# A change to a kernel

A Trainium2 kernel in raw Bass. Each change is traced through the code before it is run; then its result is given, and at the end why.

## The inputs

From the reference program:

~~~python
D_MODEL = 1024
BATCH = 1
SEQ = 512
DEPTH = 2
GRID_W = 64
CTX_LEN = 256
N_Q_HEADS = 8
N_KV_HEADS = 2
GROUP = N_Q_HEADS // N_KV_HEADS
HEAD_DIM = 64
ATTN_WIDTH = N_Q_HEADS * HEAD_DIM
KV_WIDTH = N_KV_HEADS * HEAD_DIM
CONV_WIDTH = D_MODEL - ATTN_WIDTH
IN_WIDTH = ATTN_WIDTH + 2 * KV_WIDTH + 2 * CONV_WIDTH
CONV_KERNEL = 31
CONV_PAD = CONV_KERNEL // 2
WINDOW = 128
BLOCK_Q = 128
SPAN = BLOCK_Q + 2 * WINDOW
D_FF = -(-8 * D_MODEL // (3 * 256)) * 256
ROPE_BASE = 10000.0
ROPE_HALF = HEAD_DIM // 2
ROPE_FREQS = HEAD_DIM // 4
EPS = 1e-6
NEG_INF = -1e30
SCALE = HEAD_DIM ** -0.5
kernel_name = "hybrid_swa_conformer_dit"
_drawn_inputs = setup_inputs
def setup_inputs(seed: int = 0) -> dict:
    key = jax.random.key(seed)
    ks = jax.random.split(key, 20)
    f32 = jnp.float32
    nrm = lambda k, shape, s: jax.random.normal(k, shape, f32) * s
    return {
        "x": nrm(ks[0], (BATCH, SEQ, D_MODEL), 1.0),
        "c": nrm(ks[1], (BATCH, D_MODEL), 1.0),
        "ctx": nrm(ks[2], (BATCH, CTX_LEN, D_MODEL), 1.0),
        "c_ctx": nrm(ks[3], (D_MODEL,), 1.0),
        "w_ada": nrm(ks[4], (DEPTH, D_MODEL, 6 * D_MODEL), D_MODEL ** -0.5),
        "b_ada": nrm(ks[5], (DEPTH, 6 * D_MODEL), 0.02),
        "g_mix": 1.0 + nrm(ks[6], (DEPTH, D_MODEL), 0.05),
        "w_in": nrm(ks[7], (DEPTH, D_MODEL, IN_WIDTH), D_MODEL ** -0.5),
        "attn_sink": nrm(ks[8], (DEPTH, N_Q_HEADS), 1.0),
        "w_dw": nrm(ks[9], (DEPTH, CONV_KERNEL, CONV_WIDTH), CONV_KERNEL ** -0.5),
        "b_dw": nrm(ks[10], (DEPTH, CONV_WIDTH), 0.02),
        "ln_g": 1.0 + nrm(ks[11], (DEPTH, CONV_WIDTH), 0.05),
        "ln_b": nrm(ks[12], (DEPTH, CONV_WIDTH), 0.02),
        "g_attn_out": 1.0 + nrm(ks[13], (DEPTH, ATTN_WIDTH), 0.05),
        "g_conv_out": 1.0 + nrm(ks[14], (DEPTH, CONV_WIDTH), 0.05),
        "w_out": nrm(ks[15], (DEPTH, D_MODEL, D_MODEL), D_MODEL ** -0.5),
        "g_ffn": 1.0 + nrm(ks[16], (DEPTH, D_MODEL), 0.05),
        "w_gate_up": nrm(ks[17], (DEPTH, D_MODEL, 2 * D_FF), D_MODEL ** -0.5),
        "w_down": nrm(ks[18], (DEPTH, D_FF, D_MODEL), D_FF ** -0.5),
        "g_final": 1.0 + nrm(ks[19], (D_MODEL,), 0.05),
    }
def setup_inputs(seed=0):
    import zlib
    import numpy as np
    out = dict(_drawn_inputs(seed))
    spreads = {}
    factors = {'attn_sink': 8.0, 'b_dw': 3.931, 'ln_b': 5.275}
    for name, (base, spread) in spreads.items():
        noise = np.random.default_rng([zlib.crc32(name.encode()), seed]).standard_normal(out[name].shape)
        drawn = base * np.exp(spread * noise) if base else spread * noise
        out[name] = __import__('jax').numpy.asarray(drawn.astype(out[name].dtype))
    for name, factor in factors.items():
        out[name] = (out[name] * factor).astype(out[name].dtype)
    return out
~~~

## The kernel

This version passes the check below. Parts that the changes do not touch are left out, as marked.

~~~python
import math
from contextlib import ExitStack
import numpy as np
import concourse.bass as bass
from concourse import mybir
F32, F32R, BF16 = mybir.dt.float32, mybir.dt.float32r, mybir.dt.bfloat16
ALU, ACT, AX = mybir.AluOpType, mybir.ActivationFunctionType, mybir.AxisListType
P = 128
D = 1024
DT = D // P
DEPTH = 2
N, L = 512, 256
T = N + L
TB, NB, LB = T // P, N // P, L // P
HEADS, KV, HD = 8, 2, 64
GRP = HEADS // KV
AW = HEADS * HD
CW = D - AW
CT = CW // P
# ... lines 20 to 28 left out
SCALE = HD ** -0.5
# ... lines 30 to 51 left out
FIRST, USES = {}, {}
# ... lines 53 to 61 left out
MASK_AT = [(1, 1, 2), (0, 0, 2), (0, 0, 2), (0, 0, 1)]
# ... lines 63 to 79 left out
def hybrid_backbone(nc, xT, params, w_ada, w_conv, w_mix, w_out, w_gu, w_dn0, w_dn1, w_dn2,
                    rope, ident_in, masks_in, out):
    with ExitStack() as ctx:
        def sb(name, shape, dt=F32):
            return ctx.enter_context(nc.sbuf_tensor(name, shape, dt))
        def sem(name):
            return ctx.enter_context(nc.semaphore(name))
# ... lines 87 to 97 left out
        sq = [sb(f"sq{j}", [P, T]) for j in range(2)]
        tmp = [sb(f"tmp{j}", [P, T]) for j in range(2)]
        act_out = sb("act_out", [P, T])
        rs = sb("inv_root", [P, T])
        shifted = sb("shift_product", [P, 2, 2])
# ... lines 103 to 108 stand in the diff
        gain = sb("gain", [P, DEPTH, 2, DT, 2])
        cond = sb("cond", [P, DT, 32])
        cosT = sb("cosT", [P, N])
        sinT = sb("sinT", [P, N])
        ident = sb("ident", [P, P])
# ... lines 114 to 118 left out
        per_tok = sb("per_tok", [P, 2, TB])
# ... lines 120 to 127 left out
        with ExitStack() as h_scope:
            hH = h_scope.enter_context(nc.sbuf_tensor("h_high", [P, DT, HW], F32R))
            hL = h_scope.enter_context(nc.sbuf_tensor("h_low", [P, DT, HW], F32R))
            with ExitStack() as s:
                z = s.enter_context(nc.sbuf_tensor("z_padded", [P, CT, ZW], F32))
                cv = s.enter_context(nc.sbuf_tensor("conv", [P, CT, T], F32))
                K2 = s.enter_context(nc.sbuf_tensor("k_stacked", [P, KV, 2, T], F32R))
                Q2 = s.enter_context(nc.sbuf_tensor("q_stacked", [P, HEADS, T], F32R))
            with ExitStack() as s:
                conv_high = s.enter_context(nc.sbuf_tensor("conv_high", [P, CT, ZW], F32R))
                conv_low = s.enter_context(nc.sbuf_tensor("conv_low", [P, CT, T], F32R))
                s.enter_context(nc.sbuf_tensor("gap_k_stacked", [P, KV * 2 * T], F32))
                attn_high = s.enter_context(nc.sbuf_tensor("attn_high", [P, CT, T], F32R))
                attn_low = s.enter_context(nc.sbuf_tensor("attn_low", [P, CT, T], F32R))
            with ExitStack() as s:
                s.enter_context(nc.sbuf_tensor("gap_z_conv", [P, CT * (ZW + T)], F32))
                s.enter_context(nc.sbuf_tensor("gap_k", [P, KV * 2 * T + HEADS * T - 2 * SH * RW], F32))
# ... lines 145 to 147 left out
            with ExitStack() as s:
                s.enter_context(nc.sbuf_tensor("gap_conv", [P, CT * (ZW + T)], F32))
                ada_in_u = s.enter_context(nc.sbuf_tensor("ada_in_u", [P, AGW], F32))
            with ExitStack() as s:
                s.enter_context(nc.sbuf_tensor("gap_ff", [P, 2 * max(CHUNKS) * T], F32))
# ... lines 153 to 156 left out
        with ExitStack() as s:
            prob = s.enter_context(nc.sbuf_tensor("prob", [P, 3, 5 * P], F32))
            V = s.enter_context(nc.sbuf_tensor("v_tokens", [P, TB, KV * HD], F32))
            s.enter_context(nc.sbuf_tensor("gap", [P, CT * HW - 5 * P * 3 - TB * KV * HD], F32))
            aT = s.enter_context(nc.sbuf_tensor("attn_out", [P, CT, T], F32))
            s.enter_context(nc.sbuf_tensor("gap2", [P, CT * (HW - T)], F32))
            PT = s.enter_context(nc.sbuf_tensor("probT", [P, 2, 5, GRP, P], F32))
        bank = ctx.enter_context(nc.psum_tensor("banks", [P, 8, 512], F32))
        wide = bank[:].rearrange("p b n -> p (b n)")
        ADA, SMALL, BC, PTB = 4, 5, 6, 4
# ... lines 167 to 180 left out
        slot_free = [sem(f"slot_read_out{j}") for j in range(2)]
# ... lines 182 to 186 left out
        diag_ok, bc_ok = sem("diagonal_ready"), sem("stat_broadcast_done")
        sq_ok, sq_used = sem("square_ready"), sem("square_added")
        high_ok, h_ok, rs_ok = sem("h_high_ready"), sem("h_tile_ready"), sem("inv_root_ready")
# ... lines 190 to 198 left out
        pt_ps, pt_ok = sem("prob_transposed"), sem("probT_ready")
        pv_ok, a_ok = sem("pv_done"), sem("attn_group_ready")
        dev_ok = sem("conv_deviation_squared")
        ln_d, ln_y, ln_s = sem("conv_centred"), sem("conv_scaled"), sem("conv_silu_done")
# ... lines 203 to 207 left out
        def col(name, i, layer=0):
            o = (layer * LAYER_COLS if name not in ("g_final", "cond") else 0) + OFF[name] + i
            return par[:, o:o + 1]
        def streams(context):
            return [(0, N, 0)] + ([(N, T, 1)] if context else [])
# ... lines 213 to 226 left out
        STATS = [(l, s) for l in range(DEPTH) for s in ("n1", "mean", "var", "cn", "an", "n2")] + [(DEPTH, "n1")]
        sum_index = {s: i for i, s in enumerate([s for s in STATS if s[1] in ("n1", "an", "n2")])}
        conv_sum_index = {s: i for i, s in enumerate([s for s in STATS if s[1] in ("mean", "var", "cn")])}
        stat_index = {s: i for i, s in enumerate(STATS)}
# ... lines 231 to 243 left out
        group_index = {g: i for i, g in enumerate(groups)}
        ADA_IN = {(0, "u"): 1, (0, "qkv"): 2, (0, "gu0"): 3, (0, "gu1"): 4, (0, "dn1"): 5}
        ON_PE = ("u", "qkv")
        SUM_IN, TURN_IN = {(0, "dn0"): 3, (0, "dn1"): 4, (0, "gu2"): 5}, {(0, "qkv"): 1}
# ... lines 248 to 251 left out
        def ada_units(layer, name, block):
            if (layer, name) not in ADA_IN:
                return []
            blocks = 2 * PAIRS_OF[name]
            at = (0, 1, 1, 2, 2, 3, 3, 4) if name == "qkv" else [blocks // DT * k for k in range(DT)]
# ... lines 257 to 263 stand in the diff
                place = k % 2
                uses[place] += 1
                second = {ADA_IN[0, "u"]: ada_in_u[:], ADA_IN[0, "qkv"]: ada_in_qkv}.get(g, ada_in_ff[:])
                tile = second if place else ada_raw[:]
                ADA_PLACES[g, k] = (tile, ada_in[place], 16 * uses[place], last_use[place])
                last_use[place] = (ada_mm, g * DT + k + 1) if g < 3 else (ada_read, units_before((g, k)) + 1)
        for k in range(DT):
            ADA_PLACES[0, k] = (ada_first[k][:] if k < DT - 1 else ada_raw[:], first_in[k], 16, None)
        CONV_AFTER = {("u", 6): 1, ("u", 7): 2, ("qkv", 0): 3}
        block = ctx.enter_context(nc.Block())
        @block.sync
        def _(sp):
# ... lines 276 to 287 left out
            sp.dma_start(ident[:], ident_in).then_inc(const_in, 16)
# ... lines 289 to 322 left out
            for k in range(DT):
                sp.wait_ge(y_ok, k + 1)
                sp.dma_start(out[k], x[:, k, 0:N]).then_inc(y_out, 16)
            sp.wait_ge(y_out, 16 * DT)
        @block.tensor
        def _(pe):
# ... lines 329 to 344 left out
            def ada_turn(g):
                pe.wait_ge(ada_rowed, g + 1)
                for j in range(4):
                    last = nc.tensor.transpose(bank[:, SMALL, P * j:P * j + P], ada_row[g][:, P * j:P * j + P], ident[:])
                last.then_inc(ada_tr, 1)
            def sum_ready(key):
                if key[1] in ("mean", "var", "cn"):
                    pe.wait_ge(conv_sum, conv_sum_index[key] + 1)
                else:
                    pe.wait_ge(sum_ok, sum_index[key] + 1)
            def stat_tokens(key, blocks):
                sum_ready(key)
                width = mean_col[:, 0:1] if key[1] in ("n1", "n2") else mean_col[:, 1:2]
                for b in range(blocks):
                    last = mm(bank[:, SMALL, b:b + 1], ssum[:, P * b:P * b + P], width, start=True, stop=True)
                last.then_inc(tok_mm, 1)
            def stat_broadcast(key, blocks):
                if key[1] == "mean":
                    sum_ready(key)
                    pe.wait_ge(conv_ok, (CT - 1) * (key[0] + 1))
                    lat, con = ssum[:, 0:N], ssum[:, N:T]
                else:
                    pe.wait_ge(diag_ok, root_index[key] + 1)
                    if key[1] == "cn":
# ... lines 369 to 375 stand in the diff
                last.then_inc(bc_ok, 1)
            def tile_product(w, k0_w, slot, ktiles, rhsH, rhsL, k0_rhs, cols, ready=None, after=()):
                for k in range(ktiles):
                    if ready is not None:
# ... lines 380 to 390 left out
            def gemm_block(layer, name, i, j, ktiles, rhsH, rhsL, cols, ready=None, after=()):
                pe.wait_ge(w_low, i * 2 + (2 * FIRST[layer, name] + j + 1))
                if not isinstance(i, int) or USES[layer, name] + i > 0:
                    pe.wait_ge(slot_free[j], i + USES[layer, name])
                tile_product(j, 0, j, ktiles, rhsH, rhsL, 0, cols, ready, after)
            def conv_tile(layer, k):
                j = k % 2
                turn = 2 * layer + k // 2 if j else layer
                pe.wait_ge(wd_in[j], 16 * (turn + 1))
                pe.wait_ge(zr_in[j], 16 * SH * SH * (turn + 1))
                if k == 1:
                    pe.wait_ge(rs_ok, rs_index[layer, "n1"] + 1)
                else:
                    pe.wait_ge(conv_ok, (CT - 1) * layer + k - 1)
                for g in range(TG):
                    for bk, a, b in [(0, 0, N)] + ([(1, CC, CC + L)] if layer == 0 else []):
                        for q in range(SH):
                            last = mm(bank[QC * q:QC * q + QC, BC + bk, 0:b - a], wD[:, j, g, QC * q:QC * q + QC],
# ... lines 409 to 411 left out
            def phase(layer, name, ktiles, rhsH, rhsL, cols, ready=None, key=None, blocks=TB):
                pairs = PAIRS_OF[name]
                with_ada = (layer, name) in ADA_IN and name in ON_PE
                after = {0: [], 1: []}
                if (layer, name) in SUM_IN:
# ... lines 417 to 423 stand in the diff
                    after[name == "u"].append((3, lambda: ada_turn(TURN_IN[layer, name])))
                loop = not with_ada and name != "u"
                for i in range(1 if loop else pairs):
                    for j in range(2):
                        gemm_block(layer, name, i, j, ktiles, rhsH, rhsL, cols, ready if i + j == 0 else None,
                                   after[j] if i == 0 else ())
# ... lines 430 to 438 left out
            def out_phase(layer, name, blocks):
                high, low = (conv_high, conv_low) if name == "ob" else (attn_high, attn_low)
                for t in range(DT):
# ... lines 442 to 444 left out
                    if t >= 2 or name == "oa":
                        pe.wait_ge(slot_free[m], USES[layer, name] + t // 2)
# ... lines 447 to 456 left out
            def attention(layer, blocks):
                qs = queries(layer)
                order = [(q, i) for q in range(len(qs)) for i in range(GRP)]
                unit0 = GRP * group_index[layer, 0]
                def scores(n):
                    q, i = order[n]
                    g, b, keys = qs[q]
                    u = unit0 + n
                    if n == 0:
                        pe.wait_ge(k_ok, layer + 1)
                        pe.wait_ge(q_ok, CT * layer + 2)
                        pe.wait_ge(conv_ok, (CT - 1) * (layer + 1))
                    if n < 2:
                        pe.wait_ge(slot_free[n], USES[layer, "ob"])
                    if i == 0 and q == len(qs) // 2:
                        pe.wait_ge(q_ok, CT * (layer + 1))
                    if u >= 2:
                        pe.wait_ge(exp_ok, u - 1)
                    first = 1024 * (u % 2) + (P if len(keys) == 5 else 0)
                    parts, at = [], first
                    for tiles in KEY_TILES[b]:
                        parts += [(at, P * len(tiles), Q2[:, g * GRP + i, P * b:P * b + P],
                                   key_columns(K2[:, g, part, :], tiles)) for part in range(2)]
                        at += P * len(tiles)
                    if b < NB:
                        place, m0, m1 = MASK_AT[b][0], *MASK_AT[b][1:]
                        parts.append((first + P * place, P * (m1 - m0), identb[:],
                                      maskb[:, m0:m1, :].rearrange("p m t -> p (m t)")))
                    in_bank = [at // 512 for at, *_ in parts]
                    for m, (at, w, lhs, rhs) in enumerate(parts):
                        last = mm(wide[:, at:at + w], lhs, rhs, start=in_bank[m] not in in_bank[:m],
                                  stop=in_bank[m] not in in_bank[m + 1:], skip_group_check=True)
                    last.then_inc(s_ok, 1)
                def turn(n):
                    u, keys = unit0 + n, qs[order[n][0]][2]
                    pe.wait_ge(prob_ok, u + 1)
                    if n:
                        pe.wait_ge(pt_ok, u)
# ... lines 495 to 499 left out
                    last.then_inc(pt_ps, 1)
                def values(q, m):
                    g, b, keys = qs[q]
                    n = group_index[layer, q]
                    if m == 0:
                        pe.wait_ge(pt_ok, GRP * (n + 1))
                        if q == 0:
                            pe.wait_ge(rs_ok, rs_index[layer, "var"] + 1)
                        if n >= 2:
                            pe.wait_ge(a_ok, n - 1)
                    for odd in range(2):
                        last = mm(bank[HD * odd:HD * odd + HD, BC + n % 2, 0:2 * P], V[:, keys[m], HD * g:HD * g + HD],
                                  PT[:, n % 2, m, 2 * odd:2 * odd + 2, :].rearrange("p h q -> p (h q)"),
                                  start=(m == 0), stop=(m == len(keys) - 1), tile_position=(0, HD * odd))
                    if m == len(keys) - 1:
# ... lines 515 to 525 stand in the diff
                for b in range(TB):
                    last = nc.tensor.transpose(wide[:, 512 * PTB + P * b:512 * PTB + P * b + P],
                                               tmp[0][:, P * b:P * b + P], ident[:])
                last.then_inc(v_tr, 1)
                scores(3)
                for n in range(len(order)):
                    turn(n)
                    if n + 4 < len(order):
                        scores(n + 4)
                    if n >= GRP:
                        q = n // GRP - 1
                        for m in range(len(qs[q][2])):
# ... lines 538 to 555 left out
            ada_turn(0)
            keep_busy(9)
            for layer in range(DEPTH):
# ... lines 559 to 563 left out
                for i in range(PAIRS_OF["qkv"]):
                    for j in range(2):
                        if 2 * i + j == LAST_Q:
                            break
# ... lines 568 to 574 stand in the diff
                            conv_tile(layer, CONV_AFTER["qkv", 2 * i + j])
                        if 2 * i + j == 1:
                            stat_broadcast((layer, "mean"), blocks)
                attention(layer, blocks)
                stat_tokens((layer, "cn"), blocks)
                out_phase(layer, "ob", blocks)
# ... lines 581 to 589 left out
        def _(act):
            f = nc.scalar.activation
            def split_high(layer, name, i, j):
                step = 4 if name in ("oa", "ob") else 2
                done = 2 * USES[layer, name] + (2 * j + 2 if step == 4 else j + 1)
                act.wait_ge(gemm, i * step + done)
                act.wait_ge(raw_in[j], i * 16 + 16 * (FIRST[layer, name] + 2))
                k = ktiles_after(layer, name, i)
                f(wH[j][:, 0:k, :], raw[j][:, 0:k, :], ACT.Copy).then_inc(w_high, 1)
            def first_high(j):
                act.wait_ge(raw_in[j], 16)
                f(wH[j][:], raw[j][:], ACT.Copy).then_inc(w_high, 1)
            def square(series, layer, k, src):
# ... lines 603 to 605 left out
                w = src.shape[-1]
                f(sq[n % 2][:, 0:w], src, ACT.Square).then_inc(sq_ok, 1)
            def root(key, blocks):
                act.wait_ge(tok_mm, root_index[key] + 1)
                f(per_tok[:, 0, 0:blocks], bank[:, SMALL, 0:blocks], ACT.Sqrt, bias=eps[:]).then_inc(tok_root, 1)
            def copy_root(key, width):
                act.wait_ge(bc_ok, stat_index[key] + 1)
                f(rs[:, 0:width], wide[:, 512 * BC:512 * BC + width], ACT.Copy).then_inc(rs_ok, 1)
            def high(k, src, scales):
                for a, b, scale in scales:
                    last = f(hH[:, k, hcols(a, b)], src[:, a:b], ACT.Copy, scale=scale)
                last.then_inc(high_ok, 1)
            def shift_high(layer, shift):
                for at in (N, HW - 2):
                    last = f(hH[:, :, at:at + 2], mod[:, layer, shift * DT:(shift + 1) * DT, :], ACT.Copy)
                last.then_inc(sh_high, 1)
            def ada_rows(g):
# ... lines 623 to 625 left out
                f(ada_row[g], bank[:, ADA, :], ACT.Copy).then_inc(ada_rowed, 1)
# ... lines 627 to 629 left out
            def conv_copy(layer, k, width):
                act.wait_ge(conv_mm, (CT - 1) * layer + k)
                f(cv[:, k, 0:width], wide[:, 512 * BC:512 * BC + width], ACT.Identity, bias=col("b_dw", k, layer))\
                    .then_inc(conv_ok, 1)
            def q_high(layer, t, width):
                head, j = 2 * (ROPE_INDEX[t] - 1), t % 2
                act.wait_ge(r_ok, 5 * layer + ROPE_INDEX[t] + 1)
# ... lines 637 to 651 stand in the diff
                    square("cn", layer, k, cv[:, k, 0:width])
                elif n in (12, 13, 14, 15):
                    k = n - 12
                    f(conv_high[:, k, 0:width], cv[:, k, 0:width], ACT.Copy, scale=col("g_conv", k, layer)).then_inc(conv_hi, 1)
            def attention(layer, width):
                qs = queries(layer)
                order = [(q, i) for q in range(len(qs)) for i in range(GRP)]
                unit0 = GRP * group_index[layer, 0]
                def exponential(n):
                    u, (q, i) = unit0 + n, order[n]
                    w, c = P * len(qs[q][2]), u % 4
                    act.wait_ge(max_ok, u + 1)
                    if u >= 4:
                        act.wait_ge(pt_ps, u - 3)
                    f(probs[u % 4][:, 0:w], score_place(u, qs[q][2]), ACT.Exp,
                      bias=nmax[:, c:c + 1], scale=SCALE, accum_out=psums[:, c:c + 1])
                    f(esink[:, c:c + 1], col("sink", qs[q][0] * GRP + i, layer), ACT.Exp,
                      bias=nmax[:, c:c + 1]).then_inc(exp_ok, 1)
                def prob_turned(n):
                    u, (q, i) = unit0 + n, order[n]
                    group = group_index[layer, q]
                    if n >= 2 * GRP:
                        act.wait_ge(pv_ok, group - 1)
                    w = len(qs[q][2])
                    act.wait_ge(pt_ps, u + 1)
# ... lines 677 to 689 stand in the diff
                    if n >= 0:
                        conv_norm(layer, n, width)
            act.wait_ge(par_in, 16)
            act.wait_ge(consts, 5)
            f(cond[:, :, 0:2], par[:, OFF["cond"]:OFF["cond"] + 2 * DT].rearrange("p (k v) -> p k v", v=2),
              ACT.Silu).then_inc(cond_ok, 1)
# ... lines 696 to 699 left out
            f(identb[:], ident[:], ACT.Copy)
            act.wait_ge(mask_in, 16)
            f(maskb[:].rearrange("p m t -> p (m t)"), act_out[:, 0:2 * P], ACT.Copy).then_inc(casts_ok, 1)
# ... lines 703 to 712 left out
            for layer in range(DEPTH):
# ... lines 714 to 718 left out
                for i in range(PAIRS_OF["u"]):
# ... lines 720 to 722 left out
                    split_high(layer, "u", i, 1)
                    act.wait_ge(slot_free[1], USES[layer, "u"] + i + 1)
                    if CT * layer + i:
                        act.wait_ge(z_ok, CT * layer + i)
                    for a, b, v in streams(context):
                        last = f(act_out[:, a:b], tmp[1][:, a:b], ACT.Sigmoid, bias=shifted[:, 1, v:v + 1])
                    last.then_inc(gate_ok, 1)
                ada_after(layer, "u")
                conv_copy(layer, 2, width)
                for t in range(V_TILE):
                    split_high(layer, "qkv", t // 2, t % 2)
                    if t == 2:
# ... lines 735 to 740 stand in the diff
                        act.wait_ge(r_ok, 5 * layer + 1)
                        for g in range(KV):
                            for half in range(2):
                                last = f(K2[HD * half:HD * half + HD, g, 0, :], tmp[0][HD * g:HD * g + HD, :], ACT.Copy)
                        last.then_inc(qk_high, 1)
                        conv_copy(layer, CT - 1, width)
                        act.wait_ge(k_low, layer + 1)
                        for g in range(KV):
# ... lines 749 to 759 stand in the diff
                act.wait_ge(a_ok, group_index[layer, len(queries(layer)) - 1] + 1)
                for k in range(CT):
                    square("an", layer, k, aT[:, k, 0:width])
                copy_root((layer, "cn"), width)
                for t in range(DT):
                    if t % 2:
                        split_high(layer, "ob", t // 4, t // 2 % 2)
                    if t == 2:
                        root((layer, "an"), blocks)
                    if t == 5:
                        for k in range(CT):
                            act.wait_ge(an_ok, CT * layer + k + 1)
                            f(attn_high[:, k, 0:width], aT[:, k, 0:width], ACT.Copy).then_inc(high_ok, 1)
                for t in range(DT):
                    if t % 2:
                        split_high(layer, "oa", t // 4, t // 2 % 2)
                    act.wait_ge(slot_free[t % 2], USES[layer, "oa"] + t // 2 + 1)
# ... lines 777 to 781 left out
                act.wait_ge(slot_free[1], USES[layer, "gu0"])
                copy_root((layer, "n2"), width)
                for c, tiles in enumerate(CHUNKS):
                    gu, dn = f"gu{c}", f"dn{c}"
                    ff = layer * FT + sum(CHUNKS[:c])
                    def gu_pair(i, first=False):
                        split_high(layer, gu, i, 0)
                        act.wait_ge(slot_free[0], i + (USES[layer, gu] + 1))
# ... lines 790 to 796 left out
                        f(aH[:, i, 0:width], tmp[1][:, 0:width], ACT.Copy).then_inc(ff_high, 1)
# ... lines 798 to 801 left out
                    def dn_pair(i, more=True, first=False):
                        for j in range(2):
# ... lines 804 to 807 left out
                            if c == 2:
                                n, t = sq_index[layer, "dn2"], i * 2 + j
                                act.wait_ge(slot_free[j], i + (USES[layer, dn] + 1))
                                if layer + 1 < DEPTH:
                                    for a, b, v in streams(True):
                                        last = f(hH[:, t, hcols(a, b)], x[:, t, a:b], ACT.Copy,
                                                 scale=gain[:, layer + 1, 0, bass.ds(t, 1), v])
                                    last.then_inc(high_ok, 1)
                                act.wait_ge(sq_used, i * 2 + (n + j - 1))
                                f(sq[j][:, 0:width], x[:, t, 0:width], ACT.Square).then_inc(sq_ok, 1)
                    if c == 2 and layer + 1 < DEPTH:
                        act.wait_ge(ada_cols, AG * (layer + 1) + 1)
                        act.wait_ge(gemm, 2 * USES[layer, "dn2"])
# ... lines 821 to 831 left out
        def _(dve):
            chain = Chain(dve, dve_self)
            tt, stt, ts = nc.vector.tensor_tensor, nc.vector.scalar_tensor_tensor, nc.vector.tensor_scalar
            def f32(ap):
                return ap.bitcast(F32)
            def split_low(layer, name, i, j):
                dve.wait_ge(w_high, i * 2 + (2 * FIRST[layer, name] + j + 3))
                k = ktiles_after(layer, name, i)
                tt(wL[j][:, 0:k, :], raw[j][:, 0:k, :], f32(wH[j][:, 0:k, :]), ALU.subtract).then_inc(w_low, 1)
            def add_square(series, layer, k, width):
                n = sq_index[layer, series] + k
                dve.wait_ge(sq_ok, n + 1)
                if k:
                    dve.wait_ge(sq_used, n)
                    tt(ssum[:, 0:width], ssum[:, 0:width], sq[n % 2][:, 0:width], ALU.add).then_inc(sq_used, 1)
                else:
                    nc.vector.tensor_copy(ssum[:, 0:width], sq[n % 2][:, 0:width]).then_inc(sq_used, 1)
            def sum_done(series, layer, tiles):
                dve.wait_ge(sq_used, sq_index[layer, series] + tiles)
# ... lines 851 to 860 stand in the diff
                for a, b, scale in scales:
                    last = stt(out=hL[:, k, hcols(a, b)], in0=src[:, a:b], scalar=scale,
                               in1=f32(hH[:, k, hcols(a, b)]), op0=ALU.mult, op1=ALU.subtract)
                last.then_inc(h_ok, 1)
            def shift_low(layer, shift):
                dve.wait_ge(sh_high, 2 * layer + (1 if shift == 0 else 2))
                for at in (N, HW - 2):
# ... lines 868 to 870 left out
            def scale_product(slot, context):
                src, like = product(slot, context)
                nc.vector.tensor_copy(shifted[:, slot, :], shift_cols(slot))
                tt(like(tmp[slot]), src, like(rs), ALU.mult).then_inc(slot_free[slot], 1)
# ... lines 875 to 910 left out
            def update(layer, slot, use, gate, t, context):
                dve.wait_ge(slot_free[slot], use)
                for a, b, v in streams(context):
                    xt = x[:, t, a:b]
                    last = stt(out=xt, in0=bank[:, 2 * slot + (a >= N), 0:b - a],
                               scalar=mod[:, layer, bass.ds(t + gate * DT, 1), v], in1=xt, op0=ALU.mult, op1=ALU.add)
                last.then_inc(slot_free[slot], 1)
            def gate_out(layer, name, t, context):
                n = DT * layer + t
                dve.wait_ge(gemm, 2 * USES[layer, name] + t + 1)
                if n >= 2:
                    dve.wait_ge(x_added, n - 1)
                for a, b, v in streams(context):
                    last = stt(out=tmp[t % 2][:, a:b], in0=bank[:, 2 * (t % 2) + (a >= N), 0:b - a],
                               scalar=mod[:, layer, 2 * DT + t, v:v + 1], in1=rs[:, a:b], op0=ALU.mult, op1=ALU.mult)
                last.then_inc(slot_free[t % 2], 1)
            def attention(layer, width, context):
# ... lines 928 to 941 stand in the diff
                    dve.wait_ge(s_ok, u + 1)
                    nc.vector.reduce_max(mx[:, c:c + 1], score_place(u, qs[q][2]), AX.X).then_inc(row_ok, 1)
                def neg_max(n):
                    u, (q, i) = unit0 + n, order[n]
                    c, h = u % 4, qs[q][0] * GRP + i
                    dve.wait_ge(row_ok, u + 1)
                    ts(nmax[:, c:c + 1], mx[:, c:c + 1], -SCALE, nsink[:, layer, h:h + 1], ALU.mult, ALU.min)\
                        .then_inc(max_ok, 1)
                def add_sink(n):
                    u, c = unit0 + n, (unit0 + n) % 4
                    dve.wait_ge(exp_ok, u + 1)
                    tt(psums[:, c:c + 1], psums[:, c:c + 1], esink[:, c:c + 1], ALU.add).then_inc(sink_ok, 1)
# ... lines 954 to 957 left out
                def divide(n):
                    u, w = unit0 + n, P * len(qs[order[n][0]][2])
                    dve.wait_ge(recip_ok, u + 1)
                    ts(probs[u % 4][:, 0:w], probs[u % 4][:, 0:w], psums[:, u % 4:u % 4 + 1], None, ALU.mult)\
                        .then_inc(prob_ok, 1)
                def group_out(q):
                    (g, b, _), n = qs[q], group_index[layer, q]
                    dve.wait_ge(pv_ok, n + 1)
                    nc.vector.tensor_copy(aT[:, 2 * g:2 * g + 2, P * b:P * b + P],
                                          bank[:, BC + n % 2, 0:2 * P].rearrange("p (h q) -> p h q", h=2)).then_inc(a_ok, 1)
                row_max(0)
                neg_max(0)
# ... lines 970 to 977 stand in the diff
                        row_max(n + 4)
                    if 0 <= n + 2 < len(order):
                        invert(n + 2)
                    if n + 4 < len(order):
# ... lines 982 to 991 stand in the diff
                    if n in (16, 17, 18, 19):
                        k = n - 16
                        dve.wait_ge(conv_hi, CT * layer + k + 1)
                        stt(out=conv_low[:, k, 0:width], in0=cv[:, k, 0:width], scalar=col("g_conv", k, layer),
                            in1=f32(conv_high[:, k, 0:width]), op0=ALU.mult, op1=ALU.subtract).then_inc(conv_lo, 1)
                    if n % GRP == 0 and n >= 2 * GRP:
                        group_out(n // GRP - 2)
                group_out(len(qs) - 2)
                group_out(len(qs) - 1)
            def rope_product(layer, t, context):
                dve.wait_ge(gemm, 2 * USES[layer, "qkv"] + t + 1)
# ... lines 1003 to 1007 left out
            def rope_turn(layer, t, context):
# ... lines 1009 to 1013 left out
                dve.wait_ge(slot_free[j], USES[layer, "qkv"] + t // 2 + 1)
# ... lines 1015 to 1021 left out
                tt(r[:, 0:N], r[:, 0:N], rot[:, 0:N], ALU.add).then_inc(r_ok, 1)
# ... lines 1023 to 1029 left out
            for layer in range(DEPTH):
                o = layer * LAYER_COLS + OFF["sink"]
                ts(nsink[:, layer, :], par[:, o:o + HEADS], -1.0, None, ALU.mult).then_inc(nsink_ok, 1)
# ... lines 1033 to 1048 left out
            for layer in range(DEPTH):
# ... lines 1050 to 1053 left out
                dve.wait_ge(rs_ok, rs_index[layer, "n1"] + 1)
# ... lines 1055 to 1069 left out
                def u_pair(i):
# ... lines 1071 to 1079 left out
                    dve.wait_ge(slot_free[0], use + 1)
                    dve.wait_ge(gate_ok, i + gates_before(layer, "u") + 1)
                    for a, b, v in streams(context):
                        at = PAD if a == 0 else CC + PAD
                        last = stt(out=z[:, i, at:at + b - a], in0=tmp[0][:, a:b], scalar=shifted[:, 0, v:v + 1],
                                   in1=act_out[:, a:b], op0=ALU.add, op1=ALU.mult)
                    last.then_inc(z_ok, 1)
                    dve.wait_ge(z_ok, CT * layer + i + 1)
                for i in range(PAIRS_OF["u"]):
                    u_pair(i)
                    if i:
                        taps(10 * i - 5, 10 * i + (i == 3))
# ... lines 1092 to 1097 stand in the diff
                    if t == 0:
                        dve.wait_ge(qk_high, 5 * layer + 1)
                        for g in range(KV):
                            own = slice(HD * g, HD * g + HD)
                            last = tt(K2[own, g, 1, :], tmp[0][own, :], f32(K2[own, g, 0, :]), ALU.subtract)
# ... lines 1103 to 1117 stand in the diff
                for k in range(CT):
                    add_square("an", layer, k, width)
                sum_done("an", layer, CT)
                dve.wait_ge(rs_ok, rs_index[layer, "cn"] + 1)
                for t in range(DT):
                    gate_out(layer, "ob", t, context)
                    if t % 2:
                        split_low(layer, "ob", t // 4, t // 2 % 2)
                    if t == 2:
                        diagonal((layer, "an"), blocks)
                    if t == 4:
                        dve.wait_ge(bc_ok, stat_index[layer, "an"] + 1)
                        for k in range(CT):
                            stt(out=aT[:, k, 0:width], in0=aT[:, k, 0:width], scalar=col("g_attn", k, layer),
                                in1=wide[:, 512 * BC:512 * BC + width], op0=ALU.mult, op1=ALU.mult).then_inc(an_ok, 1)
# ... lines 1133 to 1138 left out
                for t in range(DT):
                    dve.wait_ge(gemm, 2 * USES[layer, "oa"] + t + 1)
# ... lines 1141 to 1153 left out
                dve.wait_ge(rs_ok, rs_index[layer, "n2"] + 1)
                for c, tiles in enumerate(CHUNKS):
                    gu, dn = f"gu{c}", f"dn{c}"
                    ff = layer * FT + sum(CHUNKS[:c])
                    def gu_pair(i):
                        dve.wait_ge(gemm, i * 2 + (2 * USES[layer, gu] + 1))
# ... lines 1160 to 1164 left out
                        dve.wait_ge(gemm, i * 2 + (2 * USES[layer, gu] + 2))
                        scale_product(1, context)
                        split_low(layer, gu, i, 1)
                        dve.wait_ge(slot_free[1], i + (USES[layer, gu] + 1))
# ... lines 1169 to 1185 left out
                    def dn_pair(i, more=True):
                        for j in range(2):
# ... lines 1188 to 1190 left out
                            dve.wait_ge(gemm, i * 2 + (2 * USES[layer, dn] + j + 1))
# ... lines 1192 to 1195 left out
                            if c == 2:
# ... lines 1197 to 1206 left out
                                tt(ssum[:, 0:width], ssum[:, 0:width], sq[j][:, 0:width], ALU.add).then_inc(sq_used, 1)
# ... lines 1208 to 1223 left out
            dve.wait_ge(bc_ok, stat_index[DEPTH, "n1"] + 1)
            for k in range(DT):
                stt(out=x[:, k, 0:N], in0=x[:, k, 0:N], scalar=col("g_final", k), in1=wide[:, 512 * BC:512 * BC + N],
                    op0=ALU.mult, op1=ALU.mult).then_inc(y_ok, 1)
        @block.gpsimd
        def _(pool):
# ... lines 1230 to 1238 left out
            nc.gpsimd.memset(mean_col[:, 1:2], 1.0 / CW).then_inc(consts, 1)
            def load_conv(layer, k):
                pool.dma_start(wD[:, k % 2].rearrange("p g m -> p (g m)"), w_conv[layer, k]).then_inc(wd_in[k % 2], 16)
            def shift_z(layer, k):
# ... lines 1243 to 1249 left out
                else:
                    pool.wait_ge(gemm, 2 * USES[layer, "u"])
# ... lines 1252 to 1257 left out
            for layer in range(DEPTH):
                if layer:
                    pool.wait_ge(gemm, 2 * USES[layer, "u"])
# ... lines 1261 to 1280 left out
                nc.gpsimd.tensor_tensor(ssum[:, 0:w], ssum[:, 0:w], cv[:, 3, 0:w], ALU.add).then_inc(conv_sum, 1)
                def sum_squares(series):
# ... lines 1283 to 1286 left out
                    for k in (2, 3):
                        pool.wait_ge(sq_ok, n + k + 1)
                        pool.wait_ge(sq_used, n + k)
                        nc.gpsimd.tensor_tensor(ssum[:, 0:w], ssum[:, 0:w], sq[(n + k) % 2][:, 0:w], ALU.add)\
# ... lines 1291 to 1293 left out
                pool.wait_ge(bc_ok, stat_index[layer, "mean"] + 1)
                pool.wait_ge(dev_ok, CT * layer + 2)
                chain.link(nc.gpsimd.tensor_tensor(ssum[:, 0:w], cv[:, 0, 0:w], cv[:, 1, 0:w], ALU.add))
                pool.wait_ge(dev_ok, CT * layer + 3)
                chain.link(nc.gpsimd.tensor_tensor(ssum[:, 0:w], ssum[:, 0:w], cv[:, 2, 0:w], ALU.add))
                pool.wait_ge(dev_ok, CT * layer + 4)
                nc.gpsimd.tensor_tensor(ssum[:, 0:w], ssum[:, 0:w], cv[:, 3, 0:w], ALU.add).then_inc(conv_sum, 1)
                pool.wait_ge(rs_ok, rs_index[layer, "var"] + 1)
                for k in range(CT):
                    nc.gpsimd.tensor_tensor(z[:, k, 0:w], z[:, k, 0:w], rs[:, 0:w], ALU.mult).then_inc(ln_y, 1)
                pool.wait_ge(tok_mm, root_index[layer, "var"] + 1)
                sum_squares("cn")
                for t in range(DT):
                    pool.wait_ge(slot_free[t % 2], USES[layer, "ob"] + t // 2 + 1)
                    nc.gpsimd.tensor_tensor(x[:, t, 0:w], x[:, t, 0:w], tmp[t % 2][:, 0:w], ALU.add).then_inc(x_added, 1)
def ktiles_after(layer, name, i):
    p = FIRST[layer, name] + (i if isinstance(i, int) else 0) + 1
    return KTILES[min(p, PAIRS - 1)] if isinstance(i, int) else KTILES[FIRST[layer, name]]
def weight_blocks(w, outs, k_tiles):
    blocks = np.stack([np.concatenate([w[:, P * k:P * k + P, o:o + P] for k in ks], axis=2)
                       for o, ks in zip(outs, k_tiles)], axis=1)
# ... lines 1315 to 1336 left out
    return rope, np.eye(P, dtype=np.float32), masks
def kernel(**inputs):
# ... lines 1339 to 1364 left out
    rope, ident, masks = host_constants()
# ... lines 1366 to 1378 left out
~~~

## The check

Each version is built for the chip and then run in the instruction-level simulator with its race detector on. The run must end, and the outputs must be finite and agree with the reference within bounds. A version can fail by a data race, a semaphore race, a deadlock, NaN or inf, wrong values, a read of memory that it has not written, or a refusal by the build. The simulator fills memory that was never written with NaN and refuses most reads of bytes that still belong to an earlier tile.

## Change 1, to the kernel above

~~~diff
--- before.py
+++ after.py
@@ -103,6 +103,7 @@
         shifted_rot = sb("shift_product_rotated", [P, 2])
         scratch = sb("diagonals", [P, T])
         diag = scratch[:].rearrange("p (b t) -> p b t", t=P)
+        var_diag = sq[0][:].rearrange("p (b t) -> p b t", t=P)
         ada_row = [act_out[:, 0:AGW // 4]] * 3 + [scratch[:, 0:AGW // 4]] * 3
         par = sb("par", [P, COLS])
         mod = sb("mod", [P, DEPTH, MODS * DT, 2])
@@ -257,7 +258,6 @@
             return [(ADA_IN[layer, name], k) for k in range(DT) if at[k] == block]
         V_TILE, LAST_Q = 4, 5
         ROPE_INDEX = {0: 0, 1: 1, 2: 2, 3: 3, LAST_Q: 4}
-        TURNED_BY_DVE = (8, 9)
         ADA_PLACES, uses, last_use = {}, [0, 0], [(ada_mm, DT), (ada_mm, DT)]
         for g in range(1, 2 * AG):
             for k in range(DT):
@@ -369,7 +369,8 @@
                         pe.wait_ge(a_ok, group_index[key[0], len(queries(key[0])) - 1] + 1)
                     if key[1] == "an":
                         pe.wait_ge(rs_ok, rs_index[key[0], "cn"] + 1)
-                    lat, con = scratch[:, 0:N], scratch[:, N:T]
+                    place = sq[0] if key[1] == "var" else scratch
+                    lat, con = place[:, 0:N], place[:, N:T]
                 last = mm(bank[:, BC, 0:N], ones[:], lat, start=True, stop=True)
                 if blocks > NB:
                     last = mm(bank[:, BC + 1, 0:L], ones[:], con, start=True, stop=True)
@@ -417,7 +418,9 @@
                     g = SUM_IN[layer, name]
                     after[1].append((1, lambda: ada_sum(g)))
                     after[1].append((DT - 2, lambda: ada_turn(g)))
-                if key is not None:
+                if name == "u" and key is not None:
+                    after[1] += [(0, lambda: stat_tokens(key, blocks)), (6, lambda: stat_broadcast(key, blocks))]
+                elif key is not None:
                     after[0].append((5 if blocks == TB else 7, lambda: stat_tokens(key, blocks)))
                     after[1].append((0 if blocks == TB else 2, lambda: stat_broadcast(key, blocks)))
                 if (layer, name) in TURN_IN:
@@ -515,11 +518,10 @@
                         last.then_inc(pv_ok, 1)
                 turn_last = layer == 0
                 gemm_block(layer, "qkv", 2, 1, DT, hH, hL, mod_cols(blocks == TB),
-                           after=[(0, lambda: stat_tokens((layer, "var"), blocks)), (4, lambda: scores(0))])
+                           after=[(4, lambda: scores(0))])
                 if turn_last:
                     ada_turn(ADA_IN[layer, "qkv"])
                 scores(1)
-                stat_broadcast((layer, "var"), blocks)
                 scores(2)
                 pe.wait_ge(v_ok, layer + 1)
                 pe.wait_ge(ada_cols, AG * (layer + 1))
@@ -568,7 +570,9 @@
                         turn = i + j == 0 and (layer, "qkv") in TURN_IN
                         keys_or_values = 2 * i + j in (0, V_TILE)
                         gemm_block(layer, "qkv", i, j, DT, hH, hL, mod_cols(context or keys_or_values),
-                                   after=[(DT - 1, lambda: ada_turn(TURN_IN[layer, "qkv"]))] if turn else ())
+                                   after=[(DT - 1, lambda: ada_turn(TURN_IN[layer, "qkv"]))] if turn else
+                                   [(0, lambda: stat_tokens((layer, "var"), blocks)),
+                                    (5, lambda: stat_broadcast((layer, "var"), blocks))] if 2 * i + j == V_TILE else ())
                         for u in ada_units(layer, "qkv", 2 * i + j):
                             ada_unit(u)
                         if ("qkv", 2 * i + j) in CONV_AFTER:
@@ -637,15 +641,10 @@
                 f(Q2[0:HD, head, 0:width], tmp[j][0:HD, 0:width], ACT.Copy)
                 f(Q2[HD:P, head + 1, 0:width], tmp[j][HD:P, 0:width], ACT.Copy).then_inc(qk_high, 1)
             def conv_norm(layer, n, width):
-                if n in (0, 1):
-                    split_high(layer, "qkv", 2, n)
+                if n in (20, 21):
+                    split_high(layer, "qkv", 2, n - 20)
                 elif n == 5:
                     q_high(layer, LAST_Q, width)
-                elif n == 7:
-                    for k in range(CT):
-                        act.wait_ge(ln_y, CT * layer + k + 1)
-                        f(cv[:, k, 0:width], z[:, k, 0:width], ACT.Silu, bias=col("ln_b", k, layer),
-                          scale=col("ln_g", k, layer)).then_inc(ln_s, 1)
                 elif n in (8, 9, 10, 11):
                     k = n - 8
                     act.wait_ge(ln_s, CT * layer + k + 1)
@@ -677,13 +676,11 @@
                     f(PT[:, group % 2, 0:w, i % 2 * 2 + i // 2, :],
                       wide[:, 512 * PTB:512 * PTB + P * w].rearrange("p (k q) -> p k q", k=w), ACT.Copy).then_inc(pt_ok, 1)
                 for n in range(-3, len(order)):
-                    if n >= 0 and n not in TURNED_BY_DVE:
+                    if n >= 0:
                         prob_turned(n)
                     if n + 3 < len(order):
                         exponential(n + 3)
                     if n == -2:
-                        act.wait_ge(slot_free[1], USES[layer, "ob"])
-                        copy_root((layer, "var"), width)
                         act.wait_ge(v_tr, layer + 1)
                         f(V[:], wide[:, 512 * PTB:512 * PTB + T].rearrange("p (t c) -> p t c", t=TB), ACT.Copy)\
                             .then_inc(v_ready, 1)
@@ -735,6 +732,9 @@
                         for k in range(CT):
                             act.wait_ge(ln_d, CT * layer + k + 1)
                             f(cv[:, k, 0:width], z[:, k, 0:width], ACT.Square).then_inc(dev_ok, 1)
+                    if t == 3:
+                        root((layer, "var"), blocks)
+                        copy_root((layer, "var"), width)
                     if t:
                         q_high(layer, t, width)
                     else:
@@ -749,11 +749,14 @@
                             other = HD * (1 - g)
                             last = f(K2[other:other + HD, g, 1, :], K2[HD * g:HD * g + HD, g, 1, :].bitcast(F32), ACT.Copy)
                         last.then_inc(k_ok, 1)
+                for k in range(CT):
+                    act.wait_ge(ln_y, CT * layer + k + 1)
+                    f(cv[:, k, 0:width], z[:, k, 0:width], ACT.Silu, bias=col("ln_b", k, layer),
+                      scale=col("ln_g", k, layer)).then_inc(ln_s, 1)
                 act.wait_ge(slot_free[0], USES[layer, "qkv"] + 3)
                 for a, b, v in streams(True):
                     last = f(tmp[0][:, a:b], tmp[0][:, a:b], ACT.Identity, bias=shifted[:, 0, v:v + 1])
                 last.then_inc(v_ok, 1)
-                root((layer, "var"), blocks)
                 ada_after(layer, "qkv")
                 attention(layer, width)
                 root((layer, "cn"), blocks)
@@ -851,10 +854,11 @@
                 nc.vector.tensor_copy(marks[:, 0:1], ssum[:, 0:1]).then_inc(sum_ok, 1)
             def diagonal(key, blocks):
                 n = root_index[key] + 1
+                place = var_diag if key[1] == "var" else diag
                 dve.wait_ge(tok_root, n)
                 chain.link(nc.vector.reciprocal(per_tok[:, 1, 0:blocks], per_tok[:, 0, 0:blocks]))
                 for b in range(blocks):
-                    last = ts(diag[:, b, :], ident[:], per_tok[:, 1, b:b + 1], None, ALU.mult)
+                    last = ts(place[:, b, :], ident[:], per_tok[:, 1, b:b + 1], None, ALU.mult)
                 last.then_inc(diag_ok, 1)
             def low(n, k, src, scales):
                 dve.wait_ge(high_ok, n + 1)
@@ -928,14 +932,6 @@
                 qs = queries(layer)
                 order = [(q, i) for q in range(len(qs)) for i in range(GRP)]
                 unit0 = GRP * group_index[layer, 0]
-                def prob_turned(n):
-                    u, (q, i) = unit0 + n, order[n]
-                    group, w = group_index[layer, q], len(qs[q][2])
-                    dve.wait_ge(pv_ok, group - 1)
-                    dve.wait_ge(pt_ps, u + 1)
-                    nc.vector.tensor_copy(PT[:, group % 2, 0:w, i % 2 * 2 + i // 2, :],
-                                          wide[:, 512 * PTB:512 * PTB + P * w].rearrange("p (k q) -> p k q", k=w))\
-                        .then_inc(pt_ok, 1)
                 def row_max(n):
                     u, (q, _) = unit0 + n, order[n]
                     c = u % 4
@@ -970,8 +966,6 @@
                 rope_product(layer, LAST_Q, context)
                 ada_after(layer, "qkv")
                 for n in range(-3, len(order)):
-                    if n in TURNED_BY_DVE:
-                        prob_turned(n)
                     if 0 <= n + 2 < len(order):
                         add_sink(n + 2)
                     if n + 4 < len(order):
@@ -982,10 +976,9 @@
                         neg_max(n + 4)
                     if 0 <= n + 2 < len(order):
                         divide(n + 2)
-                    if n in (1, 2):
-                        split_low(layer, "qkv", 2, n - 1)
+                    if n in (22, 23):
+                        split_low(layer, "qkv", 2, n - 22)
                     if n == 3:
-                        dve.wait_ge(bc_ok, stat_index[layer, "var"] + 1)
                         rope_turn(layer, LAST_Q, context)
                     if n == 6:
                         q_low(layer, LAST_Q, width)
@@ -1092,6 +1085,15 @@
                 for t in range(V_TILE):
                     rope_product(layer, t, context or t == 0)
                     split_low(layer, "qkv", t // 2, t % 2)
+                    if t == 1:
+                        dve.wait_ge(bc_ok, stat_index[layer, "mean"] + 1)
+                        for k in range(CT):
+                            for a, b, _v in streams(context):
+                                last = stt(out=z[:, k, a:b], in0=wide[:, 512 * BC + a:512 * BC + b], scalar=-1.0 / CW,
+                                           in1=cv[:, k, a:b], op0=ALU.mult, op1=ALU.add)
+                            last.then_inc(ln_d, 1)
+                    if t == 3:
+                        diagonal((layer, "var"), blocks)
                     if t > 1:
                         q_low(layer, t - 1, width)
                     rope_turn(layer, t, context or t == 0)
@@ -1103,15 +1105,8 @@
                         last.then_inc(k_low, 1)
                     if t == 1:
                         ada_after(layer, "u")
-                        dve.wait_ge(bc_ok, stat_index[layer, "mean"] + 1)
-                        for k in range(CT):
-                            for a, b, _v in streams(context):
-                                last = stt(out=z[:, k, a:b], in0=wide[:, 512 * BC + a:512 * BC + b], scalar=-1.0 / CW,
-                                           in1=cv[:, k, a:b], op0=ALU.mult, op1=ALU.add)
-                            last.then_inc(ln_d, 1)
                 rope_product(layer, V_TILE, True)
                 q_low(layer, V_TILE - 1, width)
-                diagonal((layer, "var"), blocks)
                 attention(layer, width, context)
                 diagonal((layer, "cn"), blocks)
                 dve.wait_ge(tok_mm, root_index[layer, "cn"] + 1)
~~~

### Trace

1. The diff, hunk by hunk.
 - `var_diag` is a view of `sq[0]`.
 - `TURNED_BY_DVE` is removed.
 - `stat_broadcast` takes its "var" operand from `sq[0]`.
 - In phase "u", `stat_tokens` moves to block 1, k=0, and the broadcast to block 1, k=6 (banks SMALL=5 and BC=6,7).
 - PE attention loses both "var" statistics. They move into the `V_TILE` gemm (block 4) at k=0 and k=5.
 - ACT `conv_norm` moves the two `split_high` calls to n=20,21 and drops the Silu.
 - ACT attention turns every unit, and loses `act.wait_ge(slot_free[1], USES[layer, "ob"])` together with `copy_root((layer, "var"))`.
 - In the ACT qkv loop, t==3 gains `root` and `copy_root` for "var", and the Silu follows the loop.
 - DVE `diagonal` writes `var_diag` for "var". DVE's `prob_turned` goes, `split_low` moves to n=22,23, and a `bc_ok` wait at n==3 goes.
 - In the DVE qkv loop, centring moves earlier at t==1, and `diagonal` "var" moves to t==3.

2. Does naming `TURNED_BY_DVE` anywhere still matter? Both printed uses go with the hunk. ACT now increments `pt_ok` for all n, one per unit. For n >= 8 ACT waits `pv_ok >= group - 1`, which frees the PT half, and `pt_ps >= u + 1` before reading bank 4. The count of `pt_ok` stays one per unit, so this closes.

3. Can the late splits starve PE? `split_high(layer,"qkv",2,j)` prepares the first "ob" pair: `w_high` reaches 2F+2*2+j+3, and `split_low` waits for that number. ACT does them at n=20,21 and DVE at n=22,23. Layer 0 has 12 groups, 48 units, and layer 1 has 8 groups, 32 units, so both loops pass n=23. PE needs these weights only in `out_phase "ob"`, after attention. The remaining qkv blocks 4 and 5 use the splits of i=1, made at t=2,3. Closed.

4. Phase "u": tokens at k=0 and broadcast at k=6 of block 1. The order tok_mm, root, diag_ok, broadcast is kept. The ACT and DVE callers between them are partly left out (714 to 718, 1050 to 1053), and nothing printed makes either wait for block 1 of "u" before the diagonal. No fault is visible there.

5. Does the moved "var" chain deadlock?
 - DVE t=0 gives `r_ok` and `k_low`. ACT t=0 then does `conv_copy(CT-1)` and `k_ok`.
 - After block 1 PE issues the mean broadcast, which needs `conv_ok` and the pool's sum. DVE at t==1 waits for its `bc_ok`, having already issued `rope_product(1)` and `split_low(0,1)`.
 - `ln_d` then lets ACT at t==2 square, and `dev_ok` lets the pool raise `conv_sum`.
 - PE block 4 waits `w_low >= 2F+5`, produced by `split_low(1,0)` at t=2, and `slot_free[0] >= USES+2`, produced by slot 0's second drain at t=2. At k=0 it raises `tok_mm`.
 - ACT t=3 issues `split_high(1,1)`, then `root`. DVE t=3 issues `rope_product(3)`, `split_low(1,1)`, then `diagonal`, which waits `tok_root`. PE at k=5 sees `diag_ok` and broadcasts. ACT `copy_root` then passes.
 No cycle appears among the printed waits.

6. Is BC overwritten while the mean is still being read? The DVE centring reads banks 6,7 and raises `ln_d`; ACT raises `dev_ok`; the pool raises `conv_sum`; `stat_tokens` waits for it before the broadcast. Ordered. SMALL: layer 0's `ada_turn` lands in bank 5 during block 0. If `ada_after(layer,"u")` reads it at DVE t==1 (its body is left out), the read precedes `split_low(1,0)` on DVE's FIFO, on whose `w_low` block 4 waits.

7. `var_diag`: DVE writes `sq[0]`, 6 x 128 = 768 columns in layer 0, which is T, and 512 in layer 1, matching `place[:, 0:N]`. PE reads after `diag_ok`. ACT's later squares into `sq` follow `copy_root`, which waited `bc_ok`. The lines which might use `sq[0]` as rope scratch (1003 to 1021) are left out. The visible part closes.

8. Which contents must `rs` hold, and until when? `dve.wait_ge(rs_ok, rs_index[layer, "n1"] + 1)` precedes the "u" phase, and `scale_product` does `tt(like(tmp[slot]), src, like(rs), ALU.mult).then_inc(slot_free[slot], 1)`. So `rs` is the n1 inverse root with which each GEMM output leaves PSUM, until the projection ends. In qkv, `rope_product(layer, t, ...)` waits `gemm >= 2*USES+t+1`; its next lines are 1003 to 1007, left out. That it drains through `rs` is supported by the printed V path: `hH` is built as x times `gain` without any root, so the root has to be applied on the output; ACT later adds only `bias=shifted[:, 0, v:v + 1]` to `tmp[0]` for V, and `shifted` is filled in `scale_product`.

9. The passing code held the var copy back: `act.wait_ge(slot_free[1], USES[layer, "ob"])` stood immediately before `copy_root((layer, "var"), width)`. That value of `slot_free[1]` is reached only after DVE has drained block 5, and DVE drains block 4 before block 5. The diff deletes the wait and issues `f(rs[:, 0:width], wide[...], ACT.Copy)` at t==3, gated only by `bc_ok`.

10. Run it for layer 0. DVE has drained blocks 0 to 3 before `diagonal` at t==3, so those reads of `rs` are ordered through `diag_ok` and `bc_ok`. PE raises `bc_ok` at k=5 of block 4, while block 4's own `gemm` increment comes after k=7. `rope_product(layer, V_TILE, True)` waits for that `gemm`, and `rope_product(layer, LAST_Q, context)` for the next. ACT may therefore write `rs[:, 0:768]` before or during the drain of block 4. No wait on ACT before the copy names the block 4 or 5 drain, and DVE does not wait for `rs_ok` "var" there. DVE's own last tie to ACT is `r_ok`/`qk_high` from q_high, which follows `copy_root` on ACT.

11. Does that last tie order the accesses the other way? DVE's `q_low(layer, V_TILE - 1, width)` comes after `rope_product(layer, V_TILE, True)`, and `q_low(2)` at t==3 needs only q_high(2), issued at ACT t==2, before the copy. So block 4's read has no order with the write. Block 5's read, after q_low(3), comes after the write and takes the LayerNorm root instead of the n1 root, so the last Q tile would also be scaled wrongly.

12. Weighing: the read of `rs` in block 4's drain against ACT's copy is unordered in both layers, and the wrong scale follows from the same overwrite. The race is met first, when the detector sees the pair. The only unprinted piece is the drain body; the deleted wait and `scale_product` indicate that it reads `rs`. A data race is the forecast, with wrong values behind it.

Verdict before the run: it fails with a data race (chance of passing: 5 in 100).

### Result

The version failed with a data race.

~~~text
RaceCondition: Single-core race (core 0)
READ(inv_root) without proper synchronization with prior op WRITE(inv_root) which is Activation instruction #74, but this READ is only synchronized with Activation instructions through #73.
Prior Instruction I-6853 : ACT Activation wait:S[stat_broadcast_done]>=3 out=[dt.float32@inv_root_set:[[768, 128], [1, 768]]] in=[dt.float32@banks_set+3072:[[4096, 128], [1, 768]], 0, 1, 0] func=ActivationFunctionType.Copy  update:S[inv_root_ready]++1
Current Instruction I-8682 : DVE TensorTensor out=[dt.float32@tmp0_set:[[768, 128], [1, 768]]] in=[dt.float32@banks_set:[[4096, 128], [1, 768]], dt.float32@inv_root_set:[[768, 128], [1, 768]]] op=AluOpType.mult  update:S[slot_read_out0]++1
~~~

## Trying a fix

Step 10 found it: I-6853 is layer 0's `copy_root` for "var", with `stat_broadcast_done` at 3, and I-8682 is block 4's drain through `inv_root` into `tmp0`. Before copying, ACT has to wait for both slots' drains; at t==3 that would block `q_high(3)`.

~~~diff
--- before.py
+++ after.py
@@ -735,5 +735,4 @@
                     if t == 3:
                         root((layer, "var"), blocks)
-                        copy_root((layer, "var"), width)
                     if t:
                         q_high(layer, t, width)
@@ -750,9 +749,11 @@
                             last = f(K2[other:other + HD, g, 1, :], K2[HD * g:HD * g + HD, g, 1, :].bitcast(F32), ACT.Copy)
                         last.then_inc(k_ok, 1)
+                act.wait_ge(slot_free[0], USES[layer, "qkv"] + 3)
+                act.wait_ge(slot_free[1], USES[layer, "ob"])
+                copy_root((layer, "var"), width)
                 for k in range(CT):
                     act.wait_ge(ln_y, CT * layer + k + 1)
                     f(cv[:, k, 0:width], z[:, k, 0:width], ACT.Silu, bias=col("ln_b", k, layer),
                       scale=col("ln_g", k, layer)).then_inc(ln_s, 1)
-                act.wait_ge(slot_free[0], USES[layer, "qkv"] + 3)
                 for a, b, v in streams(True):
                     last = f(tmp[0][:, a:b], tmp[0][:, a:b], ACT.Identity, bias=shifted[:, 0, v:v + 1])
~~~

The waits put block 4's and block 5's reads of `rs` before the copy. ACT has issued `q_high(3)` by then, so DVE can pass `q_low(3)` and drain block 5, whose `scores(0)` needs nothing later from ACT. The PV products still wait for `rs_ok` before they overwrite BC. The main risk is a second fault in the moved statistics or late splits, perhaps in left-out rope lines that use `sq[0]`; a pass is more likely than not. Chance of passing: 77 in 100.

The patched version passed the check.

The pass confirms that copying after both drains cures the fault. The moved statistics, the view in `sq[0]` and the late splits stay, none tested alone, and no chip ran it. The copy now comes after the drains of blocks 4 and 5, and the V bias now waits for block 5's drain too. DVE drains block 4 before block 5, so for the copy the `slot_free[1]` wait alone covers both drains.

## Why change 1 failed

The rule is that a buffer may be overwritten only once every read of its old value is ordered before the write, across engines by a semaphore wait, which may cover earlier reads through the reader's own order. It follows from the Trainium skill's architecture page: engines run in parallel and synchronize only through semaphores, so a chip would be harmed as well. Before the change, `act.wait_ge(slot_free[1], USES[layer, "ob"])` protected the reads of the n1 root.

The trace in hindsight. The trace's forecast was right. Steps 9 to 11 decided it, and they hold. Step 8 inferred from `scale_product` and the V path that the drain multiplies by `rs`, since its body is left out; the message confirms that read. Steps 4, 6 and 7 also leaned on left-out lines; the patched version keeps those statistic moves and `var_diag` and passes, so the check finds no fault there. The wrong scale of block 5 was not observed by itself, because the race ended the run first; in the patched version the copy comes after that drain.

To carry over. When a statistic is computed earlier into a shared buffer and a wait before its copy is deleted, list every remaining reader of the old value, including drains of product blocks still in flight, and find what orders each before the copy.
